# A change to a kernel

A Trainium2 kernel in raw Bass. Each change is traced through the code before it is run; then its result is given, and at the end why.

## The inputs

From the reference program:

~~~python
D_MODEL = 1024
BATCH = 1
SEQ = 128
DEPTH = 2
DEC_BATCH = 1
DEC_SEQ = 256
PAST_LEN = 128
GRID_W = 64
EPS = 1e-6
N_MOD = 6
POOL_GROUPS = 4
POOL_WINDOWS = (2, 4, 8, 16)
POOL_DIM = D_MODEL // 2
POOL_GROUP_DIM = POOL_DIM // POOL_GROUPS
ATT_HEADS = 4
ATT_QK_DIM = 64
ATT_V_DIM = 2 * ATT_QK_DIM
ATT_QK_TOTAL = ATT_HEADS * 2 * ATT_QK_DIM
ATT_DIM = ATT_HEADS * ATT_V_DIM
ROPE_BASE = 10000.0
Q_BLOCK = 128
SSD_DIM = D_MODEL // 2
SSD_HEAD_DIM = 64
SSD_HEADS = SSD_DIM // SSD_HEAD_DIM
SSD_GROUPS = 2
SSD_STATE = 128
SSD_CONV_W = 3
SSD_CHUNK = 128
SSD_XBC_DIM = SSD_DIM + 2 * SSD_GROUPS * SSD_STATE
MIX_DIM = POOL_DIM + ATT_DIM + SSD_DIM
IN_SIZES = (POOL_DIM, ATT_QK_TOTAL, ATT_QK_TOTAL, ATT_DIM, SSD_DIM, SSD_XBC_DIM, 2 * SSD_HEADS)
IN_DIM = sum(IN_SIZES)
FFN_DIM = ((8 * D_MODEL // 3 + 127) // 128) * 128
FFN_CONV_W = 3
kernel_name = 'hybrid_flow_prefix_trunk'
~~~

The reference program's inputs, by name, type and shape:

~~~text
x_prompt: float32 [1, 128, 1024]
x_sample: float32 [1, 256, 1024]
c: float32 [1, 1024]
cache_attn_k: float32 [1, 2, 128, 4, 2, 64]
cache_attn_v: float32 [1, 2, 128, 4, 128]
state_ssd: float32 [1, 2, 2, 8, 64, 128]
c_ctx: float32 [1024]
w_mod: float32 [2, 1024, 6144]
b_mod: float32 [2, 6144]
norm1_g: float32 [2, 1024]
w_in: float32 [2, 1024, 3600]
pool_w: float32 [2, 4, 128, 128]
pool_scale: float32 [2, 512]
att_lambda: float32 [2, 4, 64]
att_subln_g: float32 [2, 128]
ssd_conv_w: float32 [2, 3, 1024]
ssd_conv_b: float32 [2, 1024]
ssd_dt_bias: float32 [2, 2, 8]
ssd_A_log: float32 [2, 2, 8]
ssd_D: float32 [2, 8]
ssd_norm_g: float32 [2, 512]
w_gate: float32 [2, 1024, 3072]
b_gate: float32 [2, 3072]
w_branch: float32 [2, 1536, 1024]
w_out: float32 [2, 1024, 1024]
norm2_g: float32 [2, 1024]
ffn_w_up: float32 [2, 1024, 5632]
ffn_conv_w: float32 [2, 3, 5632]
ffn_conv_b: float32 [2, 5632]
ffn_w_down: float32 [2, 2816, 1024]
final_norm_g: float32 [1024]
~~~

## The kernel

This version passes the check below. Parts that the changes do not touch are left out, as marked.

~~~python
from contextlib import ExitStack
import numpy as np
import concourse.bass as bass
from concourse import mybir
F32 = mybir.dt.float32
F32R = mybir.dt.float32r
ALU = mybir.AluOpType
ACT = mybir.ActivationFunctionType
AX = mybir.AxisListType
P = 128
D = 1024
KT = D // P
DEPTH = 2
SEQ, LAT, PAST = 128, 256, 128
# ... lines 15 to 20 left out
CHUNK0 = (0, P, CTX0)
NCH = 3
HEADS = 4
QK = 64
# ... lines 25 to 41 left out
G_OF = {g: i for i, g in enumerate(GROUPS)}
# ... lines 43 to 45 left out
DOWN_CUTS = ((0, 8), (8, 15), (15, FT))
# ... lines 47 to 52 left out
U_OF = {u: i for i, u in enumerate(UNITS)}
# ... lines 54 to 120 left out
MOD_NO = {lu: i for i, lu in enumerate(MODS)}
MOD_LEAD = 4
def stream_order():
    order = []
    for n in range(DEPTH * NU + MOD_LEAD):
        if n < DEPTH * NU:
            order.append((n // NU, "w", n % NU))
        l, u = divmod(n - MOD_LEAD, NU)
        if n >= MOD_LEAD and (l, u) in MOD_NO:
            order.append((l, "mod", u))
    return order
STREAM = stream_order()
NS = len(STREAM)
COLS = {}
for _u, (_k, _j, _c) in enumerate(UNITS):
    COLS[_u] = P * (DOWN_CUTS[_c][1] - DOWN_CUTS[_c][0]) if _k == DOWN else P * KT
PAR = {}
_at = 0
for _name, _n in (("n2g", KT), ("pscale", 4), ("subg", 1), ("li", 1), ("oml", 1),
                  ("cw", 24), ("cb", 8), ("ssdg", 4), ("ssdD", 4), ("bgate", 24), ("fw", 6 * FT), ("fb", 2 * FT),
                  ("dtb", 16), ("alog", 16), ("lam", 4 * QK), ("wdt", KT * 16), ("plw", 4 * P)):
    PAR[_name] = (_at, _n)
    _at += _n
NPAR = _at
NBIAS = DEPTH * (MODT + KT)
TAB = {}
_at = 0
for _name, _n in (("ident", P), ("eps", 1), ("sel", 16), ("ones", P), ("le", P), ("ge", P),
                  ("negf", P), ("negb", P), ("cos", LAT), ("sin", LAT), ("edge", 64)):
    TAB[_name] = (_at, _n)
    _at += _n
NTAB = _at
# ... lines 153 to 161 stand in the diff
NMISC = 11
NCONV = 8 + 2 * FT
# ... lines 164 to 170 stand in the diff
POOLING = (UU0 + 4, UU0 + 6, UU0 + 9, UU0 + 12)
Y_SLOTS = 2
SLOT_RMS = SLOT_Y + Y_SLOTS * NY + 1
Y_PARTS = ((0, 2), (2, 5), (5, 7))
GAP_PRODUCTS = 3
SLOT_SPLIT = U_OF[(GATE, 23, 0)] - MIX0
SLOT_RUNS = 5
ROW_SLOTS = (SLOT_Y - 2,) + tuple(SLOT_Y + Y_SLOTS * y + 1 for y in range(NY - 1))
def scan_task(s, lag=0):
    y_, rest = divmod(s - lag - SLOT_Y, Y_SLOTS)
    return y_ if rest == 0 and 0 <= y_ < NY else None
def norm_number(l, nth):
    return 2 * l + nth - 1
def count(l, per, i):
    return l * per + i + 1
class Steps:
    def __init__(self, eng, sem):
        self.eng, self.sem, self.n = eng, sem, 0
    def then(self, ins):
        ins.then_inc(self.sem, 1)
        self.n += 1
        self.eng.wait_ge(self.sem, self.n)
def tables():
    t = np.zeros((P, NTAB), np.float32)
    def put(name, a):
        at, n = TAB[name]
        t[:, at:at + n] = a
    i, j = np.arange(P)[:, None], np.arange(P)[None, :]
    put("ident", i == j)
    put("ones", 1.0)
    put("le", i <= j)
    put("ge", i >= j)
    put("negf", np.where(j >= i, 0.0, NEG))
    put("negb", np.where(j <= i, 0.0, NEG))
    tok = np.arange(LAT)
    half = QK // 2
    inv = (np.float32(10000.0) ** (-np.arange(0, half, 2, dtype=np.float32) / np.float32(half))).astype(np.float32)
    ang = np.zeros((P, LAT), np.float32)
    sign = np.zeros((P, 1), np.float32)
    for p in range(P):
        d = p % QK
        pos = (tok // GRID_W if d < half else tok % GRID_W).astype(np.float32)
        ang[p] = pos * inv[d % (half // 2)]
        sign[p] = -1.0 if d % half < half // 2 else 1.0
# ... lines 215 to 217 left out
    for g, w in enumerate(WINDOWS):
# ... lines 219 to 227 left out
def build(nc, wstream, whead, par, bias, tab, xs, xp, cvec, cvec_rows, kc, vc, st0, fng, y, newk, newv, news):
    ctx = ExitStack()
    with ctx:
        def sb(name, shape, dt=F32, where=ctx):
            return where.enter_context(nc.sbuf_tensor(name, shape, dt))
# ... lines 233 to 241 left out
        with ExitStack() as a:
# ... lines 243 to 246 left out
            ot = sb("ot", [P, HEADS, T], where=a)
# ... lines 248 to 266 left out
        sb("main_region", [P, 24 * T + 8 * T + 4 * T + 4 * UW + HEADS * T])
        with ExitStack() as a:
            qt = sb("qt", [P, HEADS, T], where=a)
            kt_ = sb("kt", [P, HEADS, PAST + T], where=a)
# ... lines 271 to 327 left out
        oss = sb("oss", [P, HEADS * NCH])
# ... lines 329 to 354 left out
        LAST = slice(3 * P, 4 * P)
# ... lines 356 to 461 left out
        exp_done = sem("exp_done")
        a_done = sem("a_done")
        tr_done = sem("tr_done")
        at_done = sem("at_done")
        av_done = sem("av_done")
        o_done = sem("o_done")
# ... lines 468 to 515 left out
        def group_read(eng, l, g):
            kind, j = GROUPS[g]
            s_, per, i = {XBC: (cv_done, NCONV, j), UP: (cv_done, NCONV, 8 + j), UU: (u_in, 4, j), QQ: (qk_in, 8, j),
                          KK: (qk_in, 8, HEADS + j), VV: (v_in, NCH, j), ZZ: (z_done, 4, j), GATE: (g_done, 24, j),
# ... lines 520 to 536 left out
        def _(sp):
# ... lines 538 to 547 left out
            for i, (l, kind, u) in enumerate(STREAM):
# ... lines 549 to 564 left out
            for i, (j0, j1) in enumerate(Y_PARTS):
# ... lines 566 to 569 left out
        def _(pool):
# ... lines 571 to 583 left out
            def load_cache(l):
                pool.dma_start(kt_[:, :, 0:PAST], kc[l]).then_inc(cache_in, 16)
# ... lines 586 to 629 left out
            def load_rows(l, y_):
# ... lines 631 to 635 left out
                else:
                    pool.wait_ge(runs_out, 16 * (l + 1))
                for d, bank in enumerate(row_banks):
                    r0 = 32 * c + SSD_H * d + 4 * g
                    row = runs_dram[l, r0:r0 + 4, :].rearrange("h t -> (h t)")
                    pool.dma_start(bank[:, :], row.partition_broadcast(P)).then_inc(rows_in[d], 16)
            pool.wait_ge(head_done, KT // 2)
            pool.dma_start(fg[:, :], fng).then_inc(fg_in, 16)
            for l in range(DEPTH):
                if l:
                    pool.wait_ge(mod_used, sum(lu[0] < l for lu in MODS))
                    pool.wait_ge(st_out, 32 * l)
                else:
                    pool.wait_ge(h_lo, SP_N1 + KT)
                load_cache(l)
                for u in range(NU):
                    if u == OUT0:
                        pool.wait_ge(mod_used, sum(lu < (l, OUT0) for lu in MODS))
                        pool.wait_ge(gb_done, count(l, 24, 23))
                        pool.dma_start(crow[:, :, :], cvec_rows).then_inc(crow_in, 16)
                    if u + AHEAD in POOL_LO:
                        lo(l, u + AHEAD)
                    if u == 4:
                        clear_pads(l)
                    if u in POOLING:
                        pooling(l, POOLING.index(u))
                    if u == MIX0 + 8:
                        pool.wait_ge(qk_done, count(l, 2 * HEADS, 2 * HEADS - 1))
                        pool.dma_start(newk[l], kt_[:, :, PAST + CTX0:PAST + T]).then_inc(k_out, 16)
                        pool.wait_ge(v_in, count(l, NCH, NCH - 1))
                        pool.dma_start(newv[l], vv[:, 3, :]).then_inc(v_out, 16)
                    if u == MIX0 + SLOT_RUNS:
                        put_runs(l)
# ... lines 669 to 675 stand in the diff
                            pool.dma_start(hst[:, d, :], st0[l, d]).then_inc(state_in, 16)
                    if u == ENDS_OUT:
                        for d in range(2):
                            pool.wait_ge(ends_kept, count(l, 2, d))
                            pool.dma_start(news[l, d], ends[:, d, :]).then_inc(st_out, 16)
                    if u == MIX0 + SLOT_RMS:
                        for g in range(2):
                            pool.wait_ge(zsq_done, 2 * l + g + 1)
                            nc.gpsimd.tensor_tensor(rst[:, 2 * g, :], rst[:, 2 * g, :], rst[:, 2 * g + 1, :], ALU.add) \
                                .then_inc(zsq_sum, 1)
                    if BRANCH0 + 5 <= u < BRANCH0 + 9:
                        for j in (2 * (u - BRANCH0 - 5), 2 * (u - BRANCH0 - 5) + 1):
                            pool.wait_ge(gb_done, count(l, 24, KT + j))
                            nc.gpsimd.tensor_tensor(gates[:, j, :], gates[:, j, :], gates[:, KT + j, :], ALU.add) \
                                .then_inc(mg_done, 1)
                    if u == LATE_ROWS - 2:
                        pool.wait_ge(qk_done, count(l, 2 * HEADS, 2 * HEADS - 1))
                        pool.wait_ge(op_done, count(l, 4, 3))
                        pool.dma_start(crow_late[:, :, :], cvec_rows).then_inc(crow_in, 16)
                    if OUT0 <= u < UP0:
                        if u == OUT0:
                            pool.wait_ge(misc_done, count(l, NMISC, 0))
                        sum_square(u - OUT0, norm_number(l, 1))
                    if u == DOWN0 + 2 and l + 1 < DEPTH:
                        pool.wait_ge(h_full, count(l, NFULL, NFULL - 1))
                        load_params(l + 1)
                    if u >= DOWN0 and UNITS[u][2] == 2:
                        if u == DOWN0 + 2:
                            pool.wait_ge(misc_done, count(l, NMISC, M_N2))
                        sum_square(UNITS[u][1], norm_number(l + 1, 0))
            pool.wait_ge(st_out, 32 * DEPTH)
            pool.wait_ge(k_out, 16 * DEPTH)
            pool.wait_ge(v_out, 16 * DEPTH)
        @block.tensor
        def _(pe):
# ... lines 711 to 733 left out
            def head_transposes(j):
# ... lines 735 to 739 left out
                for half in range(2):
                    if n:
                        pe.wait_ge(wt_in, 2 * n + half - 1)
                    for i in range(4):
                        last = nc.tensor.transpose(wt_bank[half][:, P * i:P * i + P],
                                                   head[:, 2 * j + 1, P * (4 * half + i):P * (4 * half + i) + P], ident)
# ... lines 746 to 838 left out
            def unit(l, u):
# ... lines 840 to 848 left out
                if kind == VV:
                    for c in range(NCH):
                        g = G_OF[(VV, c)]
                        bank = acc[g % BANKS] if part else open_bank(g)
                        tok = slice(CHUNK0[c], CHUNK0[c] + P)
                        for kk in range(2):
                            k = 2 * part + kk
                            wsl = slice(4 * P * kk, 4 * P * kk + 4 * P)
                            last = three(bank[:, :], hh[:, k, tok], hl[:, k, tok], wh[:, s, wsl], wl[:, s, wsl],
# ... lines 858 to 872 left out
                elif kind == DOWN:
                    g = G_OF[(DOWN, j)]
                    k0, k1 = DOWN_CUTS[part]
                    bank = open_bank(g) if part == 0 else acc[g % BANKS]
                    for k in range(k0, k1):
                        if j == 0:
                            pe.wait_ge(h_lo, count(l, NSPLIT, SP_FF + k))
                        w1, w2 = blk(k - k0)
# ... lines 881 to 940 left out
                pe.wait_ge(par_ready, l + 1)
                for k in range(KT):
                    if k == KT - 1:
                        mm(mz[0:16, :], wd[:, k, 0:16], hl[:, k, :], start=False, stop=False)
                    last = mm(mz[0:32, :], wd[:, k, :], hh[:, k, :], start=(k == 0), stop=(k == KT - 1))
                    if k < KT - 1:
                        mm(mz[0:16, :], wd[:, k, 0:16], hl[:, k, :], start=False, stop=False)
                last.then_inc(misc_done, 1)
            def time_transposes(l):
                misc_turn(l, M_DTT)
                for c in range(NCH):
                    last = mm(mz[:, 16 * c:16 * c + 16], dtc[0:32, CHUNK0[c]:CHUNK0[c] + P], tab_("sel")[0:32, :],
                              start=True, stop=True)
                last.then_inc(misc_done, 1)
            def cumulative(l):
                misc_turn(l, M_SM)
                pe.wait_ge(adt_done, l + 1)
                a3 = adt[:, :].rearrange("p (c h) -> p c h", c=NCH)
                n = NCH * SSD_H
                for d in range(2):
                    mm(mz[:, n * d:n * d + n], tri[d], a3[:, :, SSD_H * d:SSD_H * d + SSD_H], start=True, stop=True)
                mm(mz[:, 2 * n:4 * n], ones, adt[:, :], start=True, stop=True)
                pe.wait_ge(ada_done, l + 1)
                for c in range(NCH):
                    for d in range(2):
                        last = mm(mz[32 * c:32 * c + 32, 2 * P:3 * P], ada[:, c, d, :], tri[d], start=(d == 0), stop=(d == 1))
                last.then_inc(misc_done, 1)
            def scores(l, i):
                h, chunks = TASKS[i]
                if i % 2 == 0:
                    pe.wait_ge(qk_done, count(l, 2 * HEADS, 2 * h + 1))
                if i == 0:
# ... lines 973 to 983 stand in the diff
                if i:
                    pe.wait_ge(at_done, count(l, NATT, i - 1))
                elif l == 0:
                    pe.wait_ge(scale_ready, KT // 2)
                for b in range(3):
                    last = nc.tensor.transpose(mix7[:, P * b:P * b + P], pr[:, i % 2, 0, P * b:P * b + P], ident)
                if i % 2:
                    last = nc.tensor.transpose(mix7[:, LAST], weight_tiles(i, 2)[0], ident)
                last.then_inc(tr_done, 1)
# ... lines 993 to 1002 stand in the diff
                    for b, v in enumerate(tiles):
                        last = mm(value_bank(t), turned(n)[:, P * v:P * v + P], vv[:, v, P * h:P * h + P],
                                  start=(b == 0), stop=(b == len(tiles) - 1))
                last.then_inc(av_done, 1)
            def chunk(l, c):
                tok = slice(CHUNK0[c], CHUNK0[c] + P)
                pe.wait_ge(cv_out, count(l, 8 + FT, 7))
# ... lines 1010 to 1016 stand in the diff
                    nc.tensor.transpose(mix6[:, P * g:P * g + P], xbc[:, 4 + g, tok], ident)
                for g in range(2):
                    last = mm(mix6[:, P * (2 + g):P * (3 + g)], xbc[:, 4 + g, tok], xbc[:, 6 + g, tok],
                              start=True, stop=True)
                last.then_inc(xt_done, 1)
            def chunk_state(l, k):
                c, d = S_TASKS[k]
                pe.wait_ge(xw_done, count(l, 2, k))
                if k:
                    pe.wait_ge(st_done, count(l, 2, k - 1))
                else:
                    pe.wait_ge(at_done, count(l, NATT, NATT - 1))
                for g in range(2):
                    last = mm(mix7[:, 2 * P * g:2 * P * g + 2 * P], bg[:, c, P * g:P * g + P],
                              xw[:, 2 * P * g:2 * P * g + 2 * P], start=True, stop=True)
                last.then_inc(cst_done, 1)
            def end_states(l):
                pe.wait_ge(xwe_done, 2 * (l + 1))
                for d, bank in enumerate((mix6, mix7)):
                    for g in range(2):
                        last = mm(bank[:, 2 * P * g:2 * P * g + 2 * P], bge[:, P * g:P * g + P],
                                  xwe[:, d, 2 * P * g:2 * P * g + 2 * P], start=True, stop=True)
                    last.then_inc(ends_done, 1)
            def scan_out(l, y_):
                c, g = divmod(y_, 2)
                pe.wait_ge(m_done, count(l, NY, y_))
                if y_:
                    pe.wait_ge(yz_done, count(l, NY, y_ - 1))
                else:
                    pe.wait_ge(st_done, count(l, 2, 1))
                    pe.wait_ge(state_in, 32 * (l + 1))
                def term(i, n):
                    h = 4 * g + i
                    hs = slice(SSD_P * h, SSD_P * h + SSD_P)
                    ms = slice(P * i, P * i + P)
                    if n == 0:
                        return xt[:, c, hs], ee[:, 0, ms]
                    d = n - 1
                    return hst[:, (0, 3)[d] if c == 0 else (2, 1)[d], hs], eb[:, d, ms]
                nt = 3 if c < 2 else 1
                for i0 in (0, 2):
                    for n in range(nt):
                        for i in (i0, i0 + 1):
                            out = mix7[64 * (i % 2):64 * (i % 2) + 64, P * (i // 2):P * (i // 2) + P]
                            s_, m_ = term(i, n)
# ... lines 1062 to 1073 stand in the diff
                    time_transposes(l)
                if s == 3:
                    cumulative(l)
                if SLOT_PW <= s < SLOT_PW + 4:
                    j = s - SLOT_PW
                    misc_turn(l, M_PW + j)
                    pe.wait_ge(pooled, count(l, 4, j))
                    mm(mz, prm_("plw", P * j, P), gates[:, 16 + j, :], start=True, stop=True).then_inc(misc_done, 1)
                if SLOT_X <= s < SLOT_X + NCH:
                    if s == SLOT_X:
                        pe.wait_ge(exp_done, count(l, HEADS * NCH, last_part(NATT - 1)))
                    chunk(l, s - SLOT_X)
                if SLOT_A <= s < SLOT_A + 2:
                    pe.wait_ge(rooted, l + 1)
                    if s == SLOT_A:
                        pe.wait_ge(xt_in, count(l, NCH, NCH - 1))
                    else:
                        pe.wait_ge(on_done, count(l, HEADS, 1))
                    for i, bank in enumerate((mix5, mix6)):
                        for t in range(NCH):
                            last = nc.tensor.transpose(bank[:, CHUNK0[t]:CHUNK0[t] + P],
                                                       ot[:, 2 * (s - SLOT_A) + i, CHUNK0[t]:CHUNK0[t] + P], ident)
                        last.then_inc(ot_done, 1)
                if SLOT_S <= s < SLOT_S + 2:
                    chunk_state(l, s - SLOT_S)
                if scan_task(s, Y_SLOTS) is not None:
                    scan_out(l, scan_task(s, Y_SLOTS))
                if s == SLOT_RMS + 1:
                    misc_turn(l, M_SSD)
                    pe.wait_ge(xt_in, count(l, NCH, NCH - 1))
                    for g, bank in enumerate(SUM_BANKS):
                        pe.wait_ge(zsq_sum, 2 * l + g + 1)
                        mm(bank[:, 0:T], ones, rst[:, 2 * g, :], start=True, stop=True).then_inc(misc_done, 1)
# ... lines 1107 to 1131 left out
        def _(act):
# ... lines 1133 to 1172 left out
            def affine(b, scale, shift0, j):
                for v, (a0, a1) in enumerate(SEGS):
# ... lines 1175 to 1177 left out
            def transposed(j):
# ... lines 1179 to 1181 left out
                for half in range(2):
                    act.wait_ge(wt_done, 2 * n + half + 1)
                    af(wt[:, n % NWT, 4 * half:4 * half + 4, :].rearrange("p k c -> p (k c)"), wt_bank[half],
# ... lines 1185 to 1215 left out
            def prescale(l, nth):
# ... lines 1217 to 1222 left out
                for j in range(2):
                    for v, (a0, a1) in enumerate(SEGS):
                        last = af(ring[j][:, a0:a1], x[:, j, a0:a1], ACT.Identity, scale=scale[:, j, v:v + 1])
                    last.then_inc(prescaled, 1)
            def norm(l, nth):
                scale, shift0 = (sc2, 3 * KT) if nth else (sc1, 0)
                for j in range(KT):
# ... lines 1230 to 1234 left out
                    if j < 2:
                        for v, (a0, a1) in enumerate(SEGS):
# ... lines 1237 to 1261 left out
            def evac(l, g):
# ... lines 1263 to 1282 left out
                elif kind in (QQ, KK):
                    dst = qt[:, j, :] if kind == QQ else kt_[:, j, PAST:PAST + T]
                    af(dst, bank[:, 0:T], ACT.Copy).then_inc(qk_in, 1)
                elif kind == VV:
                    af(vv[:, 1 + j, :], bank[:, :], ACT.Copy).then_inc(v_in, 1)
                elif kind == ZZ:
                    if j < 2:
                        act.wait_ge(cv_out, count(l, 8 + FT, 7))
                    else:
                        act.wait_ge(z_done, count(l, 4, j - 2))
                    af(th[:, j % 2, :], bank[:, 0:T], ACT.Tanh, scale=0.5).then_inc(z_tanh, 1)
                elif kind == GATE:
                    if j >= 16:
                        act.wait_ge(op_done, count(l, 4, 3))
                    if j >= LATE_TILE:
                        act.wait_ge(mod_used, MOD_NO[l, LATE[-1]] + 1)
                    af(gates[:, j, :], bank[:, 0:T], ACT.Tanh, bias=bgh[:, j:j + 1], scale=0.5).then_inc(g_done, 1)
            def conv_silu(l, g):
                kind, j = GROUPS[g]
                n = j if kind == XBC else 8 + j
                if kind == XBC or kind == UP and j % 2 == 0:
                    act.wait_ge(cv_done, count(l, NCONV, n))
                    b_ = j % 2
                    if kind == UP and j:
                        act.wait_ge(h_full, count(l, NFULL, F_FF + j // 2 - 1))
                    af(th[:, b_, :], cv[:, b_, :], ACT.Tanh).then_inc(cv_tanh, 1)
            def probabilities(l, i):
                act.wait_ge(nm_done, count(l, NATT, i))
                if i >= 2:
                    act.wait_ge(tr_done, count(l, NATT, i - 2))
                    act.wait_ge(a_done, count(l, NATT, i - 2))
                n = 0
                for t in TASKS[i][1]:
                    for out, bank in zip(weight_tiles(i, t), score_banks(t)):
                        last = af(out, bank, ACT.Exp, bias=nmb[:, i % 2, n:n + 1], scale=SCALE,
                                  accum_out=rsm[:, i % 2, n:n + 1])
# ... lines 1319 to 1335 stand in the diff
                                  accum_out=oss[:, NCH * h + t:NCH * h + t + 1])
                    last.then_inc(o_done, 1)
                if s == 0:
                    act.wait_ge(misc_done, count(l, NMISC, M_DT))
                    af(dtc[0:32, :], mz[0:32, :], ACT.Copy).then_inc(dt_in, 1)
                if s == 2:
                    act.wait_ge(dt_raw, l + 1)
                    step.then(af(dte[:, :], dte[:, :], ACT.Exp))
                    af(dte[:, :], dte[:, :], ACT.Ln, bias=1.0).then_inc(dt_log, 1)
                if s == 3:
                    act.wait_ge(sm_done, l + 1)
                    af(ede[:, :], sm[:, 48:144], ACT.Exp).then_inc(ede_done, 1)
                if s == SLOT_X:
                    act.wait_ge(k_out, 16 * (l + 1))
                    act.wait_ge(v_out, 16 * (l + 1))
                if SLOT_X <= s < SLOT_X + NCH:
                    c = s - SLOT_X
                    act.wait_ge(xt_done, count(l, NCH, c))
                    af(xt[:, c, :], mix5[:, :], ACT.Copy)
                    af(bg[:, c, :], mix6[:, :], ACT.Copy).then_inc(xt_in, 1)
                if s == SLOT_LN:
# ... lines 1357 to 1363 stand in the diff
                    for i, bank in enumerate((mix5, mix6)):
                        h = 2 * (s - SLOT_A) + i
                        act.wait_ge(ot_done, count(l, HEADS, h))
                        af(ot[:, h, :], bank[:, 0:T], ACT.Copy, scale=sg[:, 0:1]).then_inc(on_done, 1)
                if scan_task(s) is not None:
                    y_ = scan_task(s)
                    if y_ // 2 < 2:
                        if y_:
                            act.wait_ge(y_done, count(l, NY, y_ - 1))
                        else:
                            act.wait_ge(tr_done, count(l, NATT, NATT - 1))
                        for d, bank in enumerate(row_banks):
                            act.wait_ge(rows_in[d], 16 * count(l, NY, y_))
                            last = af(eb[:, d, :], bank[:, :], ACT.Exp)
                        last.then_inc(eb_done, 1)
                    act.wait_ge(d_done, count(l, NY, y_))
                    af(ee[:, :, :], ee[:, :, :], ACT.Exp).then_inc(e_done, 1)
                if s == SLOT_RMS - 1:
                    act.wait_ge(yz_done, count(l, NY, NY - 1))
                    act.wait_ge(y_done, count(l, NY, NY - 1))
                    for g in range(2):
                        af(rst[:, 2 * g:2 * g + 2, :], zz[:, 2 * g:2 * g + 2, :], ACT.Square).then_inc(zsq_done, 1)
                if s == SLOT_RMS + 1:
                    act.preload_act_table_set(LN_EXP)
                    for g, bank in enumerate(SUM_BANKS):
                        act.wait_ge(misc_done, count(l, NMISC, M_SSD + g))
                        af(rst[:, 2 * g, :], bank[:, 0:T], ACT.Ln, bias=eps, scale=0.5 / P).then_inc(z_ss, 1)
                        act.wait_ge(z_ss, count(l, 2, g))
                        last = af(rst[:, 2 * g, :], rst[:, 2 * g, :], ACT.Exp, scale=-0.5)
                    last.then_inc(zrs_done, 1)
            act.wait_ge(cs_half, 1)
            af(cst[:, :], csh[:, :], ACT.Tanh).then_inc(cs_tanh, 1)
# ... lines 1396 to 1401 left out
            for l in range(DEPTH):
# ... lines 1403 to 1412 left out
                for u in range(NU):
# ... lines 1414 to 1471 left out
                    if MIX0 <= u <= MIX0 + SLOT_RMS + 1:
                        s = u - MIX0
                        mixers(l, s)
                        if s == SLOT_SPLIT + 1:
                            act.wait_ge(on_done, HEADS * (l + 1))
# ... lines 1477 to 1488 left out
        def _(dve):
# ... lines 1490 to 1512 left out
            def norm(l, nth):
# ... lines 1514 to 1528 left out
                def low_tile(j):
# ... lines 1530 to 1533 left out
                    for v, (a0, a1) in enumerate(SEGS):
# ... lines 1535 to 1548 left out
            def first_affine(j):
                dve.wait_ge(h_full, F_N1 + j + 1)
                b = ring[j % 4]
                for v, (a0, a1) in enumerate(SEGS):
# ... lines 1553 to 1660 left out
            def rotate(l, kind, j):
                b = gates[:, 14 + (kind == KK), 0:LAT]
                dst = qt[:, j, 0:LAT] if kind == QQ else kt_[:, j, PAST:PAST + LAT]
                dve.wait_ge(qk_in, count(l, 2 * HEADS, j + HEADS * (kind == KK)))
# ... lines 1665 to 1687 left out
            def update(l, g):
# ... lines 1689 to 1691 left out
                for v, (a0, a1) in enumerate(SEGS):
# ... lines 1693 to 1706 left out
            def softmax_max(l, i):
                dve.wait_ge(s_done, count(l, NATT, i))
                for n, t in enumerate(TASKS[i][1]):
                    both = mixes[:, 0:2, 0:PAST + LAT] if t < 2 else mixes[:, 0:2, LAST]
                    last = nc.vector.reduce_max(mxb[:, i % 2, 2 * n:2 * n + 2], both, AX.X)
                step.then(last)
                if i >= 2:
                    dve.wait_ge(exp_done, count(l, HEADS * NCH, last_part(i - 2)))
                ts(nmb[:, i % 2, 0:2 * n + 2], mxb[:, i % 2, 0:2 * n + 2], -SCALE, None, ALU.mult).then_inc(nm_done, 1)
            def softmax_mix(l, i):
                h, chunks = TASKS[i]
                for j, t in enumerate(chunks):
                    dve.wait_ge(exp_done, count(l, HEADS * NCH, NCH * h + t))
                    step.then(nc.vector.reciprocal(rcp[:, 2 * j:2 * j + 2], rsm[:, i % 2, 2 * j:2 * j + 2]))
                    step.then(tt(rcp[:, 4 + j:5 + j], rcp[:, 2 * j + 1:2 * j + 2], nlam[:, :], ALU.mult))
                    p0, p1 = weight_tiles(i, t)
                    step.then(ts(p1, p1, rcp[:, 4 + j:5 + j], None, ALU.mult))
                    last = stt(out=p0, in0=p0, scalar=rcp[:, 2 * j:2 * j + 1], in1=p1, op0=ALU.mult, op1=ALU.add)
                last.then_inc(a_done, 1)
# ... lines 1726 to 1752 left out
            def decays(l, y_):
                c, g = divmod(y_, 2)
                if y_:
                    dve.wait_ge(y_done, count(l, NY, y_ - 1))
                n = NCH * SSD_H
                for d, bank in enumerate(row_banks):
                    dve.wait_ge(rows_in[d], 16 * count(l, NY, y_))
                    for i in range(4):
                        col = n * d + SSD_H * c + 4 * g + i
                        last = stt(out=ee[:, d, P * i:P * i + P], in0=bank[:, P * i:P * i + P], scalar=nac[:, col:col + 1],
                                   in1=neg[d], op0=ALU.add, op1=ALU.add)
                last.then_inc(d_done, 1)
            def matrices(l, y_):
                c, g = divmod(y_, 2)
                if c < 2:
                    dve.wait_ge(eb_done, count(l, 4, y_))
                for d in range(2 if c < 2 else 0):
                    e3 = eb[:, d, :].rearrange("p (i t) -> p i t", i=4)
                    tt(e3, e3, xbc[:, 6 + g, CHUNK0[c]:CHUNK0[c] + P].unsqueeze(1).to_broadcast([P, 4, P]), ALU.mult)
                dve.wait_ge(e_done, count(l, NY, y_))
                step.then(tt(ee[:, 0, :], ee[:, 0, :], ee[:, 1, :], ALU.add))
                m3 = ee[:, 0, :].rearrange("p (i t) -> p i t", i=4)
                tt(m3, m3, bg[:, c, P * (2 + g):P * (3 + g)].unsqueeze(1).to_broadcast([P, 4, P]),
                   ALU.mult).then_inc(m_done, 1)
            def gate_z(l, y_):
                c, g = divmod(y_, 2)
                tok = slice(CHUNK0[c], CHUNK0[c] + P)
                dve.wait_ge(y_done, count(l, NY, y_))
                for i in range(2):
                    t_ = 2 * g + i
                    step.then(stt(out=cv[:, 0, P * i:P * i + P], in0=xbc[:, t_, tok], scalar=prm_("ssdD", t_),
                                  in1=mix7[:, P * i:P * i + P], op0=ALU.mult, op1=ALU.add))
                for i in range(2):
                    t_ = 2 * g + i
                    last = stt(out=zz[:, t_, tok], in0=cv[:, 0, P * i:P * i + P], scalar=0.5, in1=zz[:, t_, tok],
# ... lines 1788 to 1795 stand in the diff
                                 mz[:, 0:48].rearrange("p (c h) -> p c h", c=NCH),
                                 prm_("dtb", 0, 16).unsqueeze(1).to_broadcast([P, NCH, 16]), ALU.add))
                    stt(out=dte[:, :], in0=dtv[:, :], scalar=-1.0, in1=dtv[:, :], op0=ALU.mult, op1=ALU.min) \
                        .then_inc(dt_raw, 1)
                if s == 3:
                    dve.wait_ge(misc_done, count(l, NMISC, M_SM))
                    n = NCH * SSD_H
                    nc.vector.tensor_copy(sm[:, 0:2 * n], mz[:, 0:2 * n])
                    nc.vector.tensor_copy(sm[:, 4 * n:6 * n], mz[:, 2 * n:4 * n])
                    if l:
                        dve.wait_ge(runs_out, 16 * l)
                    step.then(nc.vector.tensor_copy(runs[0:32 * NCH, :], mz[0:32 * NCH, 2 * P:3 * P]))
                    total = mz[:, 2 * n:4 * n].rearrange("p (c d h) -> p d c h", c=NCH, d=2)
                    for d in range(2):
                        last = tt(sm[:, 2 * n + n * d:3 * n + n * d].rearrange("p (c h) -> p c h", c=NCH), total[:, d],
                           sm[:, n * d:n * d + n].rearrange("p (c h) -> p c h", c=NCH), ALU.subtract)
                    last.then_inc(sm_done, 1)
                if SLOT_PW <= s < SLOT_PW + 4:
                    j = s - SLOT_PW
                    dve.wait_ge(misc_done, count(l, NMISC, M_PW + j))
                    ts(ut[:, j, 0:T], mz, prm_("pscale", j), None, ALU.mult).then_inc(op_done, 1)
                if s == SLOT_SPLIT:
                    for i in range(4):
                        low(l, SP_OP + i, hl[:, i, :], ut[:, i, 0:T], hh[:, i, :])
                if scan_task(s, Y_SLOTS) is not None:
                    gate_z(l, scan_task(s, Y_SLOTS))
                if SLOT_S <= s < SLOT_S + 2:
                    enter_state(l, s - SLOT_S)
                if SLOT_S - 1 <= s < SLOT_S + 1:
                    weighted(l, s - SLOT_S + 1)
                if s == SLOT_LN + 1:
                    exponents(l)
                    dve.wait_ge(ors_done, l + 1)
                    o3 = ot[:, :, :].rearrange("p h (t d) -> p (h t) d", d=P)
                    tt(o3, o3, oss[:, :].unsqueeze(2).to_broadcast([P, HEADS * NCH, P]), ALU.mult).then_inc(rooted, 1)
                if scan_task(s) is not None:
                    decays(l, scan_task(s))
            def exponents(l):
                dve.wait_ge(ln_done, l + 1)
                for d in range(2):
                    last = tt(nac[:, 24 * d:24 * d + 24].rearrange("p (c h) -> p c h", c=NCH),
                              dte[:, :].rearrange("p (c h) -> p c h", c=NCH)[:, :, SSD_H * d:SSD_H * d + SSD_H],
                              sm[:, 24 * d:24 * d + 24].rearrange("p (c h) -> p c h", c=NCH), ALU.subtract)
                step.then(last)
            def chunk_weights(l):
                dve.wait_ge(ede_done, l + 1)
                for d in range(2):
                    last = tt(wdc[:, 24 * d:24 * d + 24].rearrange("p (c h) -> p c h", c=NCH),
                              dtt[:, :].rearrange("p (c h) -> p c h", c=NCH)[:, :, SSD_H * d:SSD_H * d + SSD_H],
# ... lines 1845 to 1852 stand in the diff
                if s == 2:
                    dve.wait_ge(dt_log, l + 1)
                    step.then(stt(out=dtt[:, :], in0=dtv[:, :], scalar=0.0, in1=dte[:, :], op0=ALU.max, op1=ALU.add))
                    ts(dte[:, :], dtt[:, :], TINY, None, ALU.max).then_inc(dt_floor, 1)
                    stt(out=adt[:, :].rearrange("p (c h) -> p c h", c=NCH), in0=dtt[:, :].rearrange("p (c h) -> p c h", c=NCH),
                        scalar=-1.0, in1=eal[:, :].unsqueeze(1).to_broadcast([P, NCH, 16]), op0=ALU.mult,
                        op1=ALU.mult).then_inc(adt_done, 1)
                    step.then(nc.vector.memset(ada[:, :, :, :], 0.0))
                    dve.wait_ge(adt_done, l + 1)
                    a3 = adt[:, :].rearrange("p (c h) -> p c h", c=NCH)
                    for d in range(2):
                        at = slice(SSD_H * d, SSD_H * d + SSD_H)
                        last = nc.vector.tensor_copy(ada[:, :, d, at], a3[:, :, at])
                    last.then_inc(ada_done, 1)
                if s == SLOT_WDC:
                    chunk_weights(l)
                if scan_task(s) is not None:
                    matrices(l, scan_task(s))
                if s == SLOT_SPLIT + 1:
                    for i in range(4):
                        low(l, SP_OT + i, hl[:, 4 + i, :], ot[:, i, :], hh[:, 4 + i, :])
                if s == SLOT_RMS + 1:
                    dve.wait_ge(zrs_done, l + 1)
                    for i in range(4):
                        stt(out=zz[:, i, :], in0=zz[:, i, :], scalar=prm_("ssdg", i), in1=rst[:, 2 * (i // 2), :],
                            op0=ALU.mult, op1=ALU.mult).then_inc(zn_done, 1)
                    scan_lows(l, 0)
            def scan_lows(l, i0):
                for i in (i0, i0 + 1):
                    low(l, SP_Z + i, osl[:, i, :], zz[:, i, :], osh[:, i, :])
            low_merged = []
            dve.wait_ge(cs_in, 32)
# ... lines 1885 to 2011 left out
def _stream(w_in, w_gate, w_branch, w_out, w_up, w_down, w_mod):
# ... lines 2013 to 2015 left out
    for what, n in [("mod", m) for m in range(MODT)] + [("w", u) for u in range(NU)]:
        if what == "mod":
            a = w_mod[:, P * n:P * n + P].T
        else:
            kind, j, part = UNITS[n]
            col = slice(P * j, P * j + P)
# ... lines 2022 to 2040 left out
def kernel(**inputs):
# ... lines 2042 to 2073 left out
    for i, (l, what, u) in enumerate(STREAM):
# ... lines 2075 to 2078 left out
    ins = {
# ... lines 2080 to 2089 left out
        "kc": kcache.transpose(0, 3, 4, 2, 1).reshape(DEPTH, P, HEADS, PAST),
# ... lines 2091 to 2094 left out
    outs = {"y": (P, KT, T), "newk": (DEPTH, P, HEADS, SEQ), "newv": (DEPTH, P, 4 * P), "news": (DEPTH, 2, P, 4 * P)}
# ... lines 2096 to 2106 left out
    nk = res["out_newk_dram"].reshape(DEPTH, 2, QK, HEADS, SEQ).transpose(0, 4, 3, 1, 2)
    nv = res["out_newv_dram"].reshape(DEPTH, SEQ, HEADS, 2 * QK)
    ns = res["out_news_dram"].reshape(DEPTH, 2, P, SSD_H, SSD_P).transpose(0, 1, 3, 4, 2)
    return tuple(np.ascontiguousarray(a[None]) for a in (yt[CTX0:], yt[:LAT], nk, nv, ns))
~~~

## The check

Each version is built for the chip and then run in the instruction-level simulator with its race detector on. The run must end, and the outputs must be finite and agree with the reference within bounds. A version can fail by a data race, a semaphore race, a deadlock, NaN or inf, wrong values, a read of memory that it has not written, or a refusal by the build. The simulator fills memory that was never written with NaN and refuses most reads of bytes that still belong to an earlier tile. The race detector takes semaphore waits and drains, with what follows from them, as order. Queue order serves between TensorE's matmuls and transposes, except in the row-tile case below; on another engine it does not order a compute instruction's write after an earlier compute instruction's read, whatever the distance. It also counts as data races, when nothing orders them, two engines on one PSUM bank and 32-partition quadrant, reads included; two matmuls from different row tiles of one tiling mode into one bank and quadrant; and two Pool instructions in which different Q7 cores both read or both write the same 16 partitions, the cores being counted from each operand's start partition. A wait on an engine's compute instruction covers its earlier compute instructions. Most reads of SBUF or PSUM bytes last written under another tensor's name are refused, padding included.

## Change 1, to the kernel above

~~~diff
--- before.py
+++ after.py
@@ -153,9 +153,12 @@
 TAB_FIRST = TAB["le"][0]
 TASKS = tuple((h, chunks) for h in range(HEADS) for chunks in ((0,), (1, 2)))
 NATT = len(TASKS)
-VALUES = tuple(([(i, TASKS[i][1][0])] if i < NATT else []) + ([(i - 1, 2)] if i and i % 2 == 0 else [])
-               for i in range(NATT + 1))
-NVAL = len(VALUES)
+HALF = P // 2
+VALUES = tuple([(i, TASKS[i][1][0])] + ([(i - 1, 2)] if i and i % 2 == 0 else []) + ([(i, 2)] if i == NATT - 1 else [])
+               for i in range(NATT))
+SCORE_AT = {NCH * (i // 2) + i % 2: i for i in range(NATT)}
+TURN_AT = {NCH * (i // 2) + 1 + 2 * (i % 2): i for i in range(NATT)}
+VALUE_AT = {NCH * (i // 2) + 2 + 2 * (i % 2) - (i == NATT - 1): i for i in range(NATT)}
 def last_part(i):
     return NCH * TASKS[i][0] + TASKS[i][1][-1]
 NY = NCH * SSD_G
@@ -164,7 +167,7 @@
 M_DT, M_DTT, M_SM, M_PW, M_SSD, M_N2 = 1, 2, 3, 4, 8, 10
 S_TASKS = ((0, 0), (1, 1))
 ENDS_KEEP, ENDS_WEIGH, ENDS_COPY, ENDS_OUT = BRANCH0 + 7, (OUT0, OUT0 + 1), DOWN0 + 3, DOWN0 + 6
-ROTATE_SLOTS = (0, 1, 2, 3, 4, 5)
+ROTATE_SLOTS = (0, 1, 2, 3, 5, 6)
 SLOT_PW, SLOT_X, SLOT_A, SLOT_S, SLOT_Y = 4, 14, 17, 17, 19
 SLOT_LN = SLOT_X + 1
 SLOT_WDC = 7
@@ -669,7 +672,7 @@
                     if u - MIX0 in ROW_SLOTS:
                         load_rows(l, ROW_SLOTS.index(u - MIX0))
                     if u == MIX0 + SLOT_X:
-                        pool.wait_ge(av_done, count(l, NVAL, NVAL - 1))
+                        pool.wait_ge(av_done, count(l, NATT, NATT - 1))
                         pool.wait_ge(k_out, 16 * (l + 1))
                         pool.wait_ge(v_out, 16 * (l + 1))
                         for d in range(2):
@@ -973,11 +976,16 @@
                     pe.wait_ge(cache_in, 32 * (l + 1))
                 if i:
                     pe.wait_ge(exp_done, count(l, HEADS * NCH, last_part(i - 1)))
+                if i and i % 2 == 0:
+                    pe.wait_ge(o_done, count(l, NATT, i - 2))
                 for t in chunks:
                     nk, k0 = (PAST + LAT, 0) if t < 2 else (SEQ, PAST + CTX0)
                     for m_, out in enumerate(score_banks(t)):
                         q = slice(QK * m_, QK * m_ + QK)
-                        last = mm(out, qt[q, h, CHUNK0[t]:CHUNK0[t] + P], kt_[q, h, k0:k0 + nk], start=True, stop=True)
+                        for n in range(2):
+                            half = slice(HALF * n, HALF * n + HALF)
+                            tok = slice(CHUNK0[t] + HALF * n, CHUNK0[t] + HALF * n + HALF)
+                            last = mm(out[half, :], qt[q, h, tok], kt_[q, h, k0:k0 + nk], start=True, stop=True)
                 last.then_inc(s_done, 1)
             def transposes(l, i):
                 pe.wait_ge(a_done, count(l, NATT, i))
@@ -993,10 +1001,11 @@
             def values(l, i):
                 if i == 0:
                     pe.wait_ge(v_in, count(l, NCH, NCH - 1))
-                pe.wait_ge(at_done, count(l, NATT, min(i, NATT - 1)))
-                pe.wait_ge(exp_done, count(l, HEADS * NCH, last_part(min(i + 1, NATT - 1))))
+                pe.wait_ge(at_done, count(l, NATT, i))
+                if i % 2 == 0 or i == NATT - 1:
+                    pe.wait_ge(exp_done, count(l, HEADS * NCH, last_part(min(i + 1, NATT - 1))))
                 if i:
-                    pe.wait_ge(o_done, count(l, NVAL, i - 1))
+                    pe.wait_ge(o_done, count(l, NATT, i - 1))
                 for n, t in VALUES[i]:
                     h = TASKS[n][0]
                     tiles = (0, 1, 2) if t < 2 else (3,)
@@ -1010,7 +1019,7 @@
                 if c:
                     pe.wait_ge(xt_in, count(l, NCH, c - 1))
                 else:
-                    pe.wait_ge(o_done, count(l, NVAL, NVAL - 1))
+                    pe.wait_ge(o_done, count(l, NATT, NATT - 1))
                 for j in range(4):
                     nc.tensor.transpose(mix5[:, P * j:P * j + P], xbc[:, j, tok], ident)
                 for g in range(2):
@@ -1062,12 +1071,12 @@
                             last = mm(out, s_, m_, start=(n == 0), stop=(n == nt - 1))
                 last.then_inc(y_done, 1)
             def mixers(l, s):
-                if 2 <= s < NVAL + 2:
-                    values(l, s - 2)
-                if s < NATT:
-                    scores(l, s)
-                if 1 <= s < NATT + 1:
-                    transposes(l, s - 1)
+                if s in VALUE_AT:
+                    values(l, VALUE_AT[s])
+                if s in SCORE_AT:
+                    scores(l, SCORE_AT[s])
+                if s in TURN_AT:
+                    transposes(l, TURN_AT[s])
                 if s == 0:
                     time_steps(l)
                 if s == 1:
@@ -1319,17 +1328,18 @@
                         n += 1
                     last.then_inc(exp_done, 1)
             def mixers(l, s):
-                if 1 <= s < NATT + 1:
-                    i = s - 1
+                if s in TURN_AT:
+                    i = TURN_AT[s]
                     act.wait_ge(tr_done, count(l, NATT, i))
                     if i >= 2:
-                        act.wait_ge(av_done, count(l, NVAL, i - 2 + i % 2))
+                        act.wait_ge(av_done, count(l, NATT, i - 2 + i % 2))
                     af(turned(i), mix7[:, 0:P * (3 if i % 2 == 0 else 4)], ACT.Copy).then_inc(at_done, 1)
-                if s < NATT:
-                    probabilities(l, s)
-                if 2 <= s < NVAL + 2:
-                    act.wait_ge(av_done, count(l, NVAL, s - 2))
-                    for d, (n, t) in enumerate(VALUES[s - 2]):
+                if s in SCORE_AT:
+                    probabilities(l, SCORE_AT[s])
+                if s in VALUE_AT:
+                    i = VALUE_AT[s]
+                    act.wait_ge(av_done, count(l, NATT, i))
+                    for d, (n, t) in enumerate(VALUES[i]):
                         h = TASKS[n][0]
                         af(ot[:, h, CHUNK0[t]:CHUNK0[t] + P], value_bank(t), ACT.Copy)
                         last = af(cv[:, 1, P * d:P * d + P], value_bank(t), ACT.Square,
@@ -1357,7 +1367,7 @@
                     act.preload_act_table_set(LN_EXP)
                     act.wait_ge(dt_floor, l + 1)
                     af(dte[:, :], dte[:, :], ACT.Ln).then_inc(ln_done, 1)
-                    act.wait_ge(o_done, count(l, NVAL, NVAL - 1))
+                    act.wait_ge(o_done, count(l, NATT, NATT - 1))
                     step.then(af(oss[:, :], oss[:, :], ACT.Ln, bias=eps, scale=1.0 / P))
                     af(oss[:, :], oss[:, :], ACT.Exp, scale=-0.5).then_inc(ors_done, 1)
                 if SLOT_A <= s < SLOT_A + 2:
@@ -1788,8 +1798,8 @@
                                op0=ALU.mult, op1=ALU.mult)
                 last.then_inc(yz_done, 1)
             def mixers_a(l, s):
-                if s < NATT:
-                    softmax_max(l, s)
+                if s in SCORE_AT:
+                    softmax_max(l, SCORE_AT[s])
                 if s == 1:
                     dve.wait_ge(misc_done, count(l, NMISC, M_DTT))
                     step.then(tt(dtv[:, :].rearrange("p (c h) -> p c h", c=NCH),
@@ -1845,8 +1855,8 @@
                               ede[:, 24 * d:24 * d + 24].rearrange("p (c h) -> p c h", c=NCH), ALU.mult)
                 last.then_inc(wdc_done, 1)
             def mixers_b(l, s):
-                if s < NATT:
-                    softmax_mix(l, s)
+                if s in SCORE_AT:
+                    softmax_mix(l, SCORE_AT[s])
                 if s in ROTATE_SLOTS:
                     i = ROTATE_SLOTS.index(s)
                     rotate(l, (QQ, KK)[i % 2], i // 2 + 1)
~~~

### Trace

1. Hunks in order.
 - Tables: `VALUES` goes from nine entries to `NATT` = 8, `NVAL` goes, and `HALF` = 64 and the maps `SCORE_AT`, `TURN_AT`, `VALUE_AT` arrive.
 - `ROTATE_SLOTS` moves its last two entries to 5, 6.
 - Pool: the `av_done` wait before `state_in` loads counts by `NATT`.
 - PE `scores`: new `o_done` wait for even i, and each score matmul is split into two 64-token halves of the output partitions.
 - PE `values`: `at_done` by i, the `exp_done` wait only for even i or i = 7, `o_done` by `NATT`.
 - PE `chunk`: `o_done` recount.
 - PE `mixers`: slots from the maps.
 - ACT `mixers`: same maps for turn, probabilities, value copies (`at_done`, `exp_done`, `o_done`, `mix7`, `ot`, `cv`, `oss`).
 - ACT `SLOT_LN`: recount.
 - DVE `mixers_a` and `mixers_b`: softmax slots from `SCORE_AT`.

2. Tables by hand, with `NCH` = 3.
 - `SCORE_AT`: 0→i0, 1→i1, 3→i2, 4→i3, 6→i4, 7→i5, 9→i6, 10→i7.
 - `TURN_AT` is 3·(i//2)+1+2·(i%2): 1→i0, 3→i1, 4→i2, 6→i3, 7→i4, 9→i5, 10→i6, and i7 at 9+1+2 = 12.
 - `VALUE_AT` is 3·(i//2)+2+2·(i%2), less 1 for i7: 2→i0, 4→i1, 5→i2, 7→i3, 8→i4, 10→i5, 11→i6, and i7 at 9+2+2−1 = 12.
 - No key collides inside a map. Between maps, i7 has its turn and its value in the same slot, 12; every other i has its value one slot after its turn.
 - `VALUES[7]` = [(7, 1), (7, 2)], and `VALUES[2]` = [(2, 0), (1, 2)]. All twelve (head, chunk) pairs are covered: chunk 2 of tasks 1, 3, 5 in entries 2, 4, 6, and of task 7 in entry 7.

3. Rotation. `rotate(l, (QQ, KK)[i % 2], i // 2 + 1)` does head 1 at slots 0, 1, head 2 at 2, 3, head 3 at 5, 6. `scores` for i even waits `qk_done` for head h = i//2: head 1 at slot 3, head 2 at slot 6, head 3 at slot 9. Each rotation is in an earlier slot, so no cycle comes from it.

4. Split scores. `out[half, :]` with half 0:64 and 64:128, lhsT `qt[q, h, tok]` of 64 rows by 64 tokens, rhs `kt_[q, h, k0:k0 + nk]` of at most 384 columns. The row tile comes from q (0 or 64), the column tile from the output's start partition, 0 or 64. The Trainium skill's tensor page allows such positions and says they must match the start partitions, which these do. The two `m_` values are two row tiles; each writes its own element of `score_banks(t)`, and `softmax_max` reads them as `mixes[:, 0:2, ...]`. The definition of the banks is left out. For one bank both halves share one row tile, and halves sit in different quadrants, so `start=True` of one half does not clear the other's bits. All 128 partitions are written.

5. Waits of the first trips.
 - Slot 0: PE `scores(0)`, DVE max, ACT exp, DVE mix.
 - Slot 1: PE `scores(1)` waits exp of task 0, then `transposes(0)` waits `a_done` 1. ACT turns i0, then exponentiates task 1.
 - Slot 2: PE `values(0)` waits `at_done` 1 and `exp_done` of task 1, both from ACT slot 1. ACT raises `o_done` to 1.
 - Slot 3: `scores(2)` waits `o_done` 1 (slot 2), then `transposes(1)` waits `a_done` 2, from DVE slot 1. ACT `TURN_AT[3]` waits `tr_done` 2, then probabilities(2).
 - Slot 4: `values(1)` waits `at_done` 2, from ACT slot 3; `scores(3)`; `transposes(2)` waits `a_done` 3, from DVE slot 3. All of these advance.

6. Middle trips.
 - `scores(4)` at slot 6 waits `o_done` 3, raised by value i2 in slot 5.
 - ACT turn i3 at slot 6 waits `av_done` for index 3−2+1 = 2, PE slot 5.
 - Turn i5 at slot 9 waits index 4, PE slot 8.
 - `values(5)` at 10 waits `at_done` 6, from slot 9.
 - `values(6)` at 11 waits `at_done` 7, from slot 10, and exp of task 7, slot 10. No cycle through slot 11.

7. Does dropping the `exp_done` wait for odd i open a bank conflict? `values(1)` at slot 4 may run while ACT still reads scores of task 2. That matters only if `value_bank` shares a bank with the scores. Its definition is left out. In the old order PE slot 3 issued `values(1)` then `scores(3)`, whose waits did not include `o_done` 2, while ACT copied values(1) after exponentiating task 3. A shared bank would have put that copy against the scores' writes in the version stated to pass. So the printed lines point to separate banks, and no race is shown here.

8. Last trip, slot 12. The PE order in `mixers` is `if s in VALUE_AT: values(l, VALUE_AT[s])`, then scores, then `if s in TURN_AT: transposes(l, TURN_AT[s])`. At s = 12 both maps give i = 7. `values(0, 7)` issues `pe.wait_ge(at_done, count(l, NATT, i))` = 8. Who raises `at_done` to 8? ACT, `af(turned(i), mix7[...], ACT.Copy).then_inc(at_done, 1)`, one increment per turn; slots 1 to 10 give seven. The eighth is at ACT slot 12 behind `act.wait_ge(tr_done, count(l, NATT, i))` = 8.
 `tr_done` 8 comes from `last.then_inc(tr_done, 1)` in `transposes(0, 7)`, which the PE issues after `values(0, 7)` in the same slot. PE waits at `at_done` 8 with 7; ACT waits at `tr_done` 8 with 7.

9. Could anything else break that ring? The wait stands in the PE's own instruction stream, so later PE instructions are not reached; the tensor queue's reorder window pulls only LDWEIGHTS ahead of matmuls, by the Trainium skill's tensor page. The `at_done` and `tr_done` increments printed are one each per task. The old schedule had `transposes(7)` at slot 8 and `values(7)` at slot 9, so the ring was not there. The ACT side's turn-before-value order would suit a shared slot; the PE's does not.

10. After it: Pool's `av_done` 8 at `SLOT_X`, `chunk`'s `o_done` 8 and `SLOT_LN`'s `o_done` 8 all depend on value i7, so they would stall too. The count changes agree with eight increments per layer.

11. Weighing. The ring in step 8 is met in layer 0 on every schedule. The possible bank conflict of step 7 rests on an unseen definition and is contradicted by the old order. The forecast is a deadlock at slot 12 of the first layer, PE in `values(0, 7)` against ACT's wait for `transposes(0, 7)`.

Verdict before the run: it deadlocks (chance of passing: 3 in 100).

### Result

The version deadlocked.

~~~text
DeadlockException: Deadlock detected!
simulate(): machine quiescent with 8 timeline(s) still parked — deadlock:
  Core 0: PE waits for ACT, ACT waits for PE.
  Core 0: PE is stuck at I-2500 (EventSemaphore, just before kernel.py:1013): at_done (Sem195) is 7 and must be >= 8. ACT I-9767 (Activation, kernel.py:1336) would add 1, but comes 1 instruction after I-9766, where ACT is stuck; 8 more instructions would add to it.
  Core 0: ACT is stuck at I-9766 (EventSemaphore, just before kernel.py:1336): tr_done (Sem194) is 7 and must be >= 8. PE I-2510 (Matmult, kernel.py:999) would add 1, but comes 9 instructions after I-2500, where PE is stuck; 8 more instructions would add to it.
  Core 0: PL is stuck at I-891 (EventSemaphore, just before kernel.py:679): av_done (Sem196) is 7 and must be >= 8. PE I-2504 (Matmult, kernel.py:1013) would add 1, but comes 4 instructions after I-2500, where PE is stuck; 8 more instructions would add to it.
  Core 0: DVE is stuck at I-12396 (TensorTensor, kernel.py:1515): hi_done (Sem129) is 40 and must be >= 41. ACT I-9777 (Activation, kernel.py:1157) would add 1, but comes 8 instructions after I-9766, where ACT is stuck; 239 more instructions would add to it.
  Core 0: SP is stuck at I-190 (DMACopy, kernel.py:567): mod_used (Sem136) is 18 and must be >= 19. DVE I-12399 (TensorScalarPtr, kernel.py:1582) would add 1, but comes 2 instructions after I-12396, where DVE is stuck; 61 more instructions would add to it.
~~~

## Trying a fix

Step 8 found this ring: the PE at I-2500 holds `at_done` at 7 against 8, ACT at I-9766 `tr_done` at 7 against 8. `transposes(0, 7)` must precede `values(0, 7)`; dropping the subtraction in `VALUE_AT` gives slot 13, leaving other slots alone.

~~~diff
--- before.py
+++ after.py
@@ -159,5 +159,5 @@
 SCORE_AT = {NCH * (i // 2) + i % 2: i for i in range(NATT)}
 TURN_AT = {NCH * (i // 2) + 1 + 2 * (i % 2): i for i in range(NATT)}
-VALUE_AT = {NCH * (i // 2) + 2 + 2 * (i % 2) - (i == NATT - 1): i for i in range(NATT)}
+VALUE_AT = {NCH * (i // 2) + 2 + 2 * (i % 2): i for i in range(NATT)}
 def last_part(i):
     return NCH * TASKS[i][0] + TASKS[i][1][-1]
~~~

Task 7 turns at slot 12 and has its values at 9 + 2 + 2 = 13, so `at_done` 8 no longer waits behind its own consumer. `chunk` at slot 14 still follows `o_done` 8, and Pool's `av_done` 8 stays reachable; no count changes. The risk is a left-out use of the banks or `cv` at slot 13, or a later race that the deadlock hid. Both look small beside the closed ring. Chance of passing: 87 in 100.

The patched version passed the check.

The run confirms that the ring is gone and that slot 13 is free enough for the checker; the patched version was not run on a chip. The patch cures the fault and changes no wait. It gives up sharing slot 12 between task 7's turn and value. Calling `transposes` before `values` in the PE's `mixers` at slot 12 alone would be another place to mend, untried. No hunk is proven alone.

## Why change 1 failed

The rule comes from the code: a wait that precedes, in one engine's stream, an instruction on which its own producer depends cannot be met. Before the change, `transposes` of the last task ran at slot 8 and its values at slots 9 and 10, so calling `values` first within a slot did no harm.

A chip would hang too (not run): the wait stands in the PE's own program, and the Trainium skill's "Debugging Trainium Hangs" page gives unsatisfiable semaphore waits as a cause of hangs.

The trace in hindsight. The trace's forecast was right, and step 8 decided it.

Step 7 is false in "A shared bank would have put that copy against the scores' writes". In the old ACT slot 3 the copy of `values(1)` came after `probabilities(3)`, which waits `nm_done`, behind `s_done` of `scores(3)`; copy and scores were ordered, so a shared bank would have shown no race there. For `value_bank(1)` the conclusion stands for another reason: `scores(3)` covers chunks 1 and 2, which `softmax_max` reads as columns 0 to 383 and 384 to 511 of both score banks, so in a shared bank it would have overwritten `values(1)` before the copy and given wrong values. That argument does not reach the bank of chunk 2, whose entries keep the `exp_done` wait.

Steps 4 and 7 rest on left-out bank definitions. The patched version keeps the split scores and the dropped `exp_done` waits, so the checker found no race in either.

To carry over. When slot tables reschedule work across engines, list any slot where a producer and its consumer for the same task coincide, and check the call order inside that slot on each engine, especially for the entry carrying a special-case offset.
